# A change to a kernel

A Trainium2 kernel in Tile. Each change is traced through the code before it is run; then its result is given, and at the end why.

## The inputs

From the reference program:

~~~python
D_MODEL = 1024
BATCH = 1
SEQ = 512
DEPTH = 2
N_MIXERS = 2
RMS_EPS = 1e-6
ROPE_THETA = 10000.0
Q_BLOCK = 128
MAX_POS_OFFSET = 4096
DA_HEADS = 8
DA_QK_DIM = 64
DA_V_DIM = 2 * DA_QK_DIM
DA_WIDTH = DA_HEADS * DA_V_DIM
MLA_HEADS = 8
MLA_Q_LORA = 384
MLA_KV_LORA = 256
MLA_NOPE = 128
MLA_ROPE = 64
MLA_V = 128
MLA_WIDTH = MLA_HEADS * MLA_V
MLA_IN = MLA_Q_LORA + MLA_KV_LORA + MLA_ROPE + MLA_WIDTH
DEPTH_2 = 1
D_MIX = D_MODEL
HEAD_DIM = 64
D_ATTN = D_MIX // 2
N_HEADS = D_ATTN // HEAD_DIM
D_CONV = D_MIX - D_ATTN
D_IN = 3 * D_ATTN + 2 * D_CONV
CONV_WIDTH = 31
DILATED_BRANCHES = ((128, 1), (512, 4), (2048, 16))
ATTN_BLOCK = 128
N_GROUPS = 4
EXPERTS_PER_GROUP = 8
N_EXPERTS = N_GROUPS * EXPERTS_PER_GROUP
TOP_K_INNER = 2
D_EXPERT = D_MODEL // 2
MOE_BLOCK = 256
NORM_EPS = 1e-6
N_MOD = 6
_drawn_inputs = setup_inputs
def setup_inputs(seed=0):
    out = dict(first_inputs(seed))
    for name, value in second_inputs(seed + 1).items():
        if name != "x":
            out[name + "_2"] = value
    return out
def setup_inputs(seed=0):
    import zlib
    import numpy as np
    out = dict(_drawn_inputs(seed))
    spreads = {}
    factors = {'norm_g0': 4.371,
     'lam_q1': 4.156,
     'lam_k1': 5.876,
     'lam_q2': 8.0,
     'lam_k2': 8.0,
     'subln_g': 5.071,
     'ada_b1': 3.972,
     'norm_g1': 7.307,
     'q_a_norm_g': 8.0,
     'kv_a_norm_g': 6.588,
     'b_mod_2': 4.143,
     'g_norm1_2': 8.0,
     'conv_b_2': 8.0,
     'conv_ln_g_2': 8.0,
     'conv_ln_b_2': 8.0,
     'g_norm2_2': 4.768,
     'b_router_group_2': 5.712,
     'b_router_expert_2': 8.0}
    for name, (base, spread) in spreads.items():
        noise = np.random.default_rng([zlib.crc32(name.encode()), seed]).standard_normal(out[name].shape)
        drawn = base * np.exp(spread * noise) if base else spread * noise
        out[name] = __import__('jax').numpy.asarray(drawn.astype(out[name].dtype))
    for name, factor in factors.items():
        out[name] = (out[name] * factor).astype(out[name].dtype)
    return out
~~~

## The kernel

This version passes the check below. Parts that the changes do not touch are left out, as marked.

~~~python
import math
from contextlib import ExitStack
import numpy as np
import concourse.bass as bass
import concourse.tile as tile
from concourse import mybir
from concourse._compat import with_exitstack
from concourse.masks import make_identity
F32 = mybir.dt.float32
F32R = mybir.dt.float32r
I32 = mybir.dt.int32
AF = mybir.ActivationFunctionType
# ... lines 13 to 15 left out
P = 128
D = 1024
S = 512
KT = D // P
TT = S // P
# ... lines 21 to 33 left out
def packed_constants():
# ... lines 35 to 46 left out
    for j in range(2):
        for i in range(TT):
            k[:, K_AID + 4 * j + i] = j * S + i * P + np.arange(P) + 1
    half = 32
    inv = np.power(10000.0, -np.arange(half) / half).astype(np.float32)
    k[:, K_INV] = np.tile(inv, 4)
    for i in range(8):
        k[np.arange(P), K_DIAG + i * P + np.arange(P)] = -8.0 * 2.0 ** -(i + 1)
    return k
class Block:
    def __init__(self, ctx, tc, I, out):
        self.tc, self.nc, self.I, self.out = tc, tc.nc, I, out
        self.const = ctx.enter_context(tc.tile_pool(name="const", bufs=1))
        self.ps = ctx.enter_context(tc.tile_pool(name="ps", bufs=1, space=PSUM))
        self.dram = ctx.enter_context(tc.tile_pool(name="dram", bufs=1, space=bass.MemoryType.DRAM))
        self.later = []
# ... lines 63 to 69 stand in the diff
        self.win = [mybir.EngineType.Activation, mybir.EngineType.DVE]
    def bank(self, tag, bufs):
        return self.ps.tile([P, 512], F32, tag=tag, bufs=bufs, name="ps_" + tag)
    def mm(self):
        return self.bank("mm", 4)
    def sc(self):
        return self.bank("sc", 2)
    def tp(self):
        return self.bank("tp", 1)
    def pv(self):
        return self.bank("pv", 1)
    def ring(self):
        self.nring += 1
        more = self.wr2 is not None and self.nring % (self.nraw + 4) >= self.nraw
        pool, bufs = (self.wr2, 4) if more else (self.wr, self.nraw)
        return pool.tile([P, 1024], F32, tag="raw", name="raw", bufs=bufs)
    def load_raw(self, src):
        dims = list(src.shape[1:])
        raw = self.ring()
# ... lines 89 to 98 left out
    def split_w(self, raw, perm=None):
        nc = self.nc
        kt, n = raw.shape[1:]
        hi = self.wr.tile([P, 512], F32R, tag="hi", name="hi")[:, :kt * n].rearrange("p (k n) -> p k n", k=kt)
        lo = self.wr.tile([P, 512], F32R, tag="lo", name="lo")[:, :kt * n].rearrange("p (k n) -> p k n", k=kt)
        if perm is None:
            nc.scalar.copy(hi, raw)
            nc.gpsimd.tensor_tensor(lo, raw, hi, op=ALU.subtract)
        else:
            m, t, i = perm
            r = raw.rearrange("p k (m t i) -> p k m t i", m=m, t=t)
            for j in range(t):
                f = lambda x: x[:, :, j * m * i:(j + 1) * m * i].rearrange("p k (m i) -> p k m i", m=m)
                nc.scalar.copy(f(hi), r[:, :, :, j])
                nc.gpsimd.tensor_tensor(f(lo), r[:, :, :, j], f(hi), op=ALU.subtract)
        return hi, lo
    def weights(self, src, perm=None, seen=None):
        kt = src.shape[1]
        n = int(np.prod(src.shape[2:]))
        big, small = max(1, 1024 // n), max(1, 512 // n)
        for k0 in range(0, kt, big):
            kb = min(big, kt - k0)
            raw = self.load_raw(src[:, k0:k0 + kb])
            for k1 in range(0, kb, small):
# ... lines 123 to 125 left out
                hi, lo = self.split_w(raw[:, k1:k1 + kn, :], perm)
                yield k0 + k1, kn, hi, lo
    def proj_f(self, tiles, src, rhs, perm=None, seen=None):
        nc = self.nc
        kt = src.shape[1]
        w = int(np.prod(src.shape[2:])) // len(tiles)
        for k0, kn, hi, lo in self.weights(src, perm, seen):
            for i, t in enumerate(tiles):
                for k in range(kn):
                    rh, rl = rhs(k0 + k)
                    wh, wl = hi[:, k, i * w:(i + 1) * w], lo[:, k, i * w:(i + 1) * w]
                    first, last = k0 + k == 0, k0 + k == kt - 1
# ... lines 138 to 141 left out
    def scaled(self, pool, A):
        nc = self.nc
        hh = pool.tile([P, KT, S], F32R, tag="hh", name="xh")
        hl = pool.tile([P, KT, S], F32R, tag="hl", name="xl")
# ... lines 146 to 150 left out
    def proj_x(self, src, rhs, B):
# ... lines 152 to 160 left out
        self.drain(self.proj_f(t, src, rhs, seen=seen))
# ... lines 162 to 164 left out
    def proj_t(self, tiles, src, lhs):
        nc = self.nc
        kt = src.shape[1]
        for t in tiles:
            nc.tensor.matmul(t, self.zrow[:, 0:P], self.zrow, start=True, stop=True)
        for k0, kn, hi, lo in self.weights(src):
            for tt in range(TT):
                o = tiles[tt // 2][:, (tt % 2) * 256:(tt % 2) * 256 + 256]
                for k in range(kn):
                    xh, xl = lhs(k0 + k)
                    xh, xl = xh[:, tt * P:(tt + 1) * P], xl[:, tt * P:(tt + 1) * P]
                    wh, wl = hi[:, k, :], lo[:, k, :]
# ... lines 177 to 180 left out
    def acc_t(self, tiles, wts, kt, lhs):
        nc = self.nc
        for tt in range(TT):
            o = tiles[tt // 2][:, (tt % 2) * 256:(tt % 2) * 256 + 256]
            for k in range(kt):
                xh, xl = lhs(k)
                xh, xl = xh[:, tt * P:(tt + 1) * P], xl[:, tt * P:(tt + 1) * P]
                wh, wl = wts(k)
# ... lines 189 to 192 left out
    def split_x(self, hi, lo, src, lo_eng=None):
        nc = self.nc
        nc.scalar.copy(hi, src)
        (lo_eng or nc.vector).tensor_tensor(lo, src, hi, op=ALU.subtract)
    def split_p(self, hi, lo, src, parts=None):
# ... lines 198 to 202 left out
    def setup(self):
        nc, I, const = self.nc, self.I, self.const
        self.ident = const.tile([P, P], F32, name="ident")
# ... lines 206 to 214 left out
        self.silu = [const.tile([P, KT], F32, name=f"silu{i}") for i in range(2)]
        def columns(pool, names, dma, name):
            rows = []
            prow = pool.tile([P, P], F32, name=name)
            at = 0
# ... lines 220 to 321 left out
    def square(self, acc, t, scale=1.0, tag="acc0", bufs=1, add=None, sq=None):
# ... lines 323 to 330 left out
        (add or nc.vector).tensor_tensor(acc, acc, sq, op=ALU.add)
# ... lines 332 to 334 left out
        for i, acc in enumerate(accs):
# ... lines 336 to 341 left out
    def rstd(self, acc, n, eps=EPS, sums=None):
        V = self.nc.vector
# ... lines 344 to 354 left out
        for tt in range(TT):
# ... lines 356 to 359 left out
        V = self.nc.vector
# ... lines 361 to 366 left out
        for _ in range(3):
# ... lines 368 to 371 left out
    def make_h(self, pool, src, rstd, A, B):
        h, steps = self.h_steps(pool, src, rstd, A, B)
        self.drain(steps)
        return h
    def h_steps(self, pool, src, rstd, A, B):
        nc = self.nc
        hh = pool.tile([P, KT, S], F32R, tag="hh", name="hh")
        hl = pool.tile([P, KT, S], F32R, tag="hl", name="hl")
        def steps():
# ... lines 381 to 388 left out
    def rope(self, a, b, rows, pool, twice=False):
# ... lines 390 to 400 left out
        hl = pool.tile([P, 3, 1024], F32R, tag="rhl", name="rhl", bufs=1)
# ... lines 402 to 417 left out
        for kt in range(nk):
# ... lines 419 to 421 left out
    def residual(self, parts, src, gate, x, done=None, early=False, last=None):
        nc = self.nc
        def product(t, w, rhs, ks, start, stop):
            for f2 in range(2):
                for k in ks:
                    rh, rl = rhs(k)
                    wh, wl = (a[:, k, f2 * P:(f2 + 1) * P] for a in w)
                    nc.tensor.matmul(t[f2], wh, rh, start=start and k == ks[0], stop=False)
                    nc.tensor.matmul(t[f2], wh, rl, start=False, stop=False)
                    nc.tensor.matmul(t[f2], wl, rh, start=False, stop=stop and k == ks[-1])
# ... lines 432 to 445 left out
        for half in range(2):
# ... lines 447 to 471 left out
        I = self.I
# ... lines 473 to 480 left out
    def drain(*gens):
        for g in gens:
            for _ in g:
                pass
# ... lines 485 to 498 left out
        while name not in self.mods:
# ... lines 500 to 502 left out
        for _ in range(n):
# ... lines 504 to 512 left out
        for _ in steps:
# ... lines 514 to 527 left out
    def layer0(self):
        nc, tc, I = self.nc, self.tc, self.I
        w = I["w_in0"].rearrange("(k p) f -> p k f", p=P)
        with tc.tile_pool(name="da", bufs=1) as pl, tc.tile_pool(name="dar", bufs=2) as pr:
            units = [{} for _ in range(4)]
            h = self.first_unit(units[0], w, pl, pr)
            with tc.tile_pool(name="sp", bufs=1, side="right") as self.sp:
                self.drain(self.more)
# ... lines 536 to 545 left out
            A = self.affine(self.col["norm_g1"], self.mod("ada1")[:, 8:16], "A1")
# ... lines 547 to 552 left out
        self.acc = [None] if scale is None else [None, None]
# ... lines 554 to 567 left out
    def x_norm(self, out):
        self.drain(out)
# ... lines 570 to 574 left out
        self.rx = self.tmp.tile([P, 512], F32, tag="on", name="rx", bufs=1)
# ... lines 576 to 589 left out
    def da_rope(self, U, part, t, pr):
        hl = self.rope(t[0], t[1], P, pr, twice=(part == 1))
# ... lines 592 to 601 left out
    def first_unit(self, U, w, pl, pr):
        nc, I = self.nc, self.I
        V = nc.vector
        ada = self.const.tile([P, 16], F32, name="ada0")
        A = self.const.tile([P, KT], F32, name="A0")
# ... lines 607 to 609 left out
        h, steps = self.h_steps(pl, self.xT, self.rstd0, A, ada)
# ... lines 611 to 615 left out
        rows = {}
# ... lines 617 to 650 left out
        for j in range(4):
# ... lines 652 to 657 left out
            for part in range(2):
                hi, lo = self.split_w(rqk[:, :, 256 * part:256 * part + 256], (4, 2, 32))
                for i in range(2):
                    for k in range(2):
                        rh, rl = h(2 * j + k)
                        wh, wl = hi[:, k, i * P:(i + 1) * P], lo[:, k, i * P:(i + 1) * P]
                        t, first, last = qk[part][i], j + k == 0, 2 * j + k == KT - 1
# ... lines 665 to 667 left out
            hi, lo = self.split_w(rv[:, j % 2 * 2:j % 2 * 2 + 2, :])
            for tt in range(TT):
                o = vt[tt // 2][:, (tt % 2) * 256:(tt % 2) * 256 + 256]
                for k in range(2):
                    xh, xl = (x[:, tt * P:(tt + 1) * P] for x in h(2 * j + k))
                    wh, wl = hi[:, k, :], lo[:, k, :]
# ... lines 674 to 693 left out
        for kt in range(4):
# ... lines 695 to 698 left out
    def da_att(self, U, u, pl, pr):
# ... lines 700 to 732 left out
        def finish(i):
# ... lines 734 to 743 left out
            if qt == 3:
                o = out["o"]
                on = self.tmp.tile([P, 512], F32, tag="on", name="on", bufs=1)
                acc = self.square(None, o, tag="acc1")
                y = []
                def norm():
                    y.append(self.rstd(acc, 128, sums=sums[hd]))
                    self.drain(U["z"])
                    nc.vector.scalar_tensor_tensor(on, o, self.subg, U["zs"][:, hd, :], op0=ALU.mult, op1=ALU.mult)
                def gated():
                    nc.vector.tensor_tensor(on, on, self.rspread(y[0]), op=ALU.mult)
                    self.split_x(oh[:, hd, :], ol[:, hd, :], on)
# ... lines 756 to 764 left out
    def layer1(self):
        nc, tc, I = self.nc, self.tc, self.I
        w = I["w_in1"].rearrange("(k p) f -> p k f", p=P)
        self.phase = 1
        with tc.tile_pool(name="la", bufs=1) as pl:
# ... lines 770 to 775 left out
            rr = rope.enter_context(tc.tile_pool(name="lrope", bufs=2, side="right"))
            with tc.tile_pool(name="lraw", bufs=1) as pr:
                for name, c0, n, g in (("c", 384, 2, "kv_a_norm_g"), ("q", 0, 3, "q_a_norm_g")):
# ... lines 779 to 786 left out
                    for i in range(0, n if name == "q" else 0, 2):
                        m = min(2, n - i)
                        t = [self.mm() for _ in range(m)]
                        self.drain(self.proj_f(t, w[:, :, c0 + i * P:c0 + (i + m) * P], h))
# ... lines 791 to 794 left out
                    if name == "q":
                        t = self.mm()
                        self.drain(self.proj_f([t], w[:, :, 640:704], h))
# ... lines 798 to 809 left out
                    if name == "q":
# ... lines 811 to 813 left out
                        self.drain(units[0]["z"])
                    lat[name] = lambda k, lh=lh, ll=ll: (lh[:, k, :], ll[:, k, :])
            with ExitStack() as st:
                prs = [st.enter_context(tc.tile_pool(name="lar0", bufs=1))]
                for g in range(2):
                    a, b = self.mm(), self.mm()
                    self.drain(self.proj_f([a, b], wq[:, :, 4 * g:4 * g + 4, 128:192], lat["q"], perm=(4, 2, 32)))
                    hl = self.rope(a, b, P, rr)
                    for m in range(4):
                        self.move_q(qps[:, 4 * g + m, :], hl[32 * m:32 * m + 32])
                self.drain(self.la_proj(units[0], 0, lat, pl, prs[0]))
                self.pull_mods(2)
                rope.close()
                prs.append(st.enter_context(tc.tile_pool(name="lar1", bufs=1)))
# ... lines 828 to 838 left out
                self.drain(self.la_out(units[3], 3, self.x_done(None, self.col["final_norm_g"], prs[0])))
    def la_proj(self, U, hp, lat, pl, pr):
        nc, I = self.nc, self.I
# ... lines 842 to 870 left out
    def la_att(self, U, hp, kps, pl, pr):
# ... lines 872 to 898 left out
        def finish(i):
# ... lines 900 to 909 left out
            if qt == 3:
                self.drain(U["z"])
                on = self.tmp.tile([P, 512], F32, tag="on", name="on", bufs=1)
# ... lines 913 to 917 left out
    def block2(self):
        nc, tc, I = self.nc, self.tc, self.I
        w = I["w_in_2"][0].rearrange("(k p) f -> p k f", p=P)
        wo = I["w_out_2"][0]
        V = nc.vector
# ... lines 923 to 930 left out
        rx = self.tmp.tile([P, 512], F32, tag="on", name="rx", bufs=1)
        nc.scalar.copy(rx, self.rspread(y12))
        A = self.affine(self.col["g_norm1_2"], self.mod("mod0")[:, 8:16], "A2")
        V.tensor_tensor(A, A, g, op=ALU.mult)
        hp = self.hp
        with tc.tile_pool(name="dl", bufs=1) as pl, tc.tile_pool(name="dlr", bufs=2) as pr:
# ... lines 937 to 957 left out
            self.drain(self.conv_in(0, y, w, h, pl, pr))
            for c in (1, 2, 3):
                self.mix(self.conv_in(c, y, w, h, pl, pr), 2.6)
                self.drain(conv[c - 1])
# ... lines 962 to 975 left out
            self.drain(conv)
# ... lines 977 to 980 left out
            parts = [(0, lambda k: (oh[:, k, :], ol[:, k, :]))]
# ... lines 982 to 1003 left out
        for _ in att:
# ... lines 1005 to 1034 left out
        acc = self.mm()
# ... lines 1036 to 1044 left out
        acc = self.mm()
# ... lines 1046 to 1058 left out
        yh = pl.tile([P, 8, 512], F32R, tag="hh", name="yh")
        yl = pl.tile([P, 8, 512], F32R, tag="hl", name="yl")
# ... lines 1061 to 1065 left out
            th = self.tmp.tile([P, 512], F32, tag="on", name="th", bufs=1)
# ... lines 1067 to 1080 left out
    def dl_qk(self, U, j, w, h, pl, pr):
# ... lines 1082 to 1084 left out
        for part in range(2):
            t = self.mm()
            yield from self.proj_f([t], w[:, :, part * 512 + j * P:part * 512 + j * P + P], h)
            hl = pr.tile([P, 3, 512], F32R, tag="dhl", name="dhl")
# ... lines 1089 to 1098 left out
    def dl_att(self, U, j, o_parts, pr, dist, cnt, diag):
# ... lines 1100 to 1125 left out
        def finish(i):
# ... lines 1127 to 1135 left out
            self.transpose_p(pp.pop(i), nk, ph[:, :nk, qc], pq[:, :nk, qc])
            if qt % 2:
                for kt in range(nk):
                    q0 = P if kt == qt else 0
                    oc = o[:, qt // 2 * 256 + q0:qt // 2 * 256 + 256]
                    a, b = vh[:, kt, :], vl[:, kt, :]
                    nc.tensor.matmul(oc, a, ph[:, kt, q0:], start=(kt == 0), stop=False)
                    nc.tensor.matmul(oc, a, pq[:, kt, q0:], start=False, stop=False)
                    nc.tensor.matmul(oc, b, ph[:, kt, q0:], start=False, stop=(kt == qt))
            if qt == 3:
                r = slice(64 * m, 64 * m + 64)
                self.split_x(oh[r], ol[r], o[r, :])
        yield from self.pipeline(8, score, soft, finish)
    def router_weights(self, pl):
        nc, I, const = self.nc, self.I, self.const
        self.A3 = self.affine(self.col["g_norm2_2"], self.mod("mod2")[:, 0:8], "A3")
        wr = pl.tile([P, 2, KT, 36], F32, name="wrt")
# ... lines 1153 to 1158 left out
        col = lambda c: c.unsqueeze(2).broadcast_to([P, KT, 36])
        nc.vector.tensor_tensor(wb, w, col(self.mod("mod1")[:, 8:16]), op=ALU.mult)
        nc.vector.tensor_tensor(w, w, col(self.A3), op=ALU.mult)
        t = self.tp()
        for k in range(KT):
            nc.tensor.matmul(t[:, 0:36], self.ones[1], wb[:, k, :], start=(k == 0), stop=(k == KT - 1))
        nc.vector.tensor_tensor(self.lb, self.lb, t[:, 0:36], op=ALU.add)
        self.lw = w
    def logits(self, k):
        nc = self.nc
        if k == 0:
            self.lg = self.sc()
            nc.tensor.matmul(self.lg, self.zrow[:, 0:P], self.zrow, start=True, stop=True)
        for tt in range(TT):
            nc.tensor.matmul(self.lg[:, tt * 36:tt * 36 + 36], self.xT[:, k, tt * P:(tt + 1) * P], self.lw[:, k, :],
                             start=False, stop=(k == KT - 1), skip_group_check=True)
    def route(self, pl, rp):
        nc, const = self.nc, self.const
        V = nc.vector
# ... lines 1178 to 1192 stand in the diff
            n[0] += 1
            return pool.tile(shape, F32, name=f"r{n[0]}")
        def bc(a, shape):
            return a.broadcast_to(shape)
        T3 = [P, TT, 32]
        L = new([P, TT, 36], pl)
        V.tensor_tensor(L, self.lg[:, :TT * 36].rearrange("p (t f) -> p t f", t=TT), bc(y.unsqueeze(2), [P, TT, 36]),
                        op=ALU.mult)
        V.tensor_tensor(L, L, bc(self.lb.unsqueeze(1), [P, TT, 36]), op=ALU.add)
        G, E = L[:, :, 0:4], L[:, :, 4:36]
        def first_max(src, w, oh):
            m, b, eq = new([P, TT], pl), new([P, TT], pl), new([P, TT, w])
# ... lines 1205 to 1211 left out
        gm, _ = first_max(G, 4, og)
        off = new([P, TT, 4])
        V.tensor_scalar(off, og, 1.0, HUGE, op0=ALU.subtract, op1=ALU.mult)
# ... lines 1215 to 1231 left out
        pp = self.sc()
# ... lines 1233 to 1238 left out
        V.reduce_sum(rk, t4, axis=AX.X)
        V.tensor_scalar(rb, rk, 63.5, 1.0 / 128.0, op0=ALU.subtract, op1=ALU.mult)
        V.tensor_scalar(rb, rb, MAGIC, None, op0=ALU.add)
        V.tensor_scalar(rb, rb, MAGIC, None, op0=ALU.subtract)
# ... lines 1243 to 1258 left out
    def slots_of(self, rp, bc, K, R):
        nc, V = self.nc, self.nc.vector
        G, gm, m, b, oh, C, ls, rk = (R[x] for x in ("G", "gm", "m", "b", "oh", "C", "ls", "rk"))
        n = [0]
        def new(shape):
            n[0] += 1
            return rp.tile(shape, F32, name=f"s{n[0]}")
# ... lines 1266 to 1269 left out
        V.tensor_tensor(gd, G, bc(gm.unsqueeze(2), [P, TT, 4]), op=ALU.subtract)
        nc.scalar.activation(gd, gd, AF.Exp)
        V.reduce_sum(pg, gd, axis=AX.X)
        V.reciprocal(pg, pg)
        e2 = new([P, TT])
        V.tensor_tensor(e2, m[1], m[0], op=ALU.subtract)
        nc.scalar.activation(e2, e2, AF.Exp)
        r = new([P, TT])
        V.tensor_scalar(r, e2, 1.0, None, op0=ALU.add)
# ... lines 1279 to 1315 left out
        V.tensor_tensor(b7, i7, bc(end.unsqueeze(1), [1, 7, 32]), op=ALU.is_lt)
        V.tensor_tensor(a7, a7, b7, op=ALU.mult)
# ... lines 1318 to 1320 left out
        V.tensor_scalar(b7, i7, 128.0, 128.0, op0=ALU.mult, op1=ALU.add)
        V.tensor_tensor(b7, b7, bc(s32.unsqueeze(1), [1, 7, 32]), op=ALU.add)
        V.tensor_tensor(b7, b7, a7, op=ALU.mult)
# ... lines 1324 to 1338 left out
        pos, ov, an, sl, blk = (new([P, 2, TT]) for _ in range(5))
        V.tensor_tensor(pos, rk, st, op=ALU.subtract)
        tiles_over(ov, pos, [P, 2, TT])
        V.scalar_tensor_tensor(sl, ov, -128.0, pos, op0=ALU.mult, op1=ALU.add)
        V.tensor_scalar(an, ov, 0.0, None, op0=ALU.is_gt)
        V.tensor_tensor(bs, bs, ov, op=ALU.add)
        V.tensor_tensor(bs, bs, eid, op=ALU.subtract)
        V.scalar_tensor_tensor(bs, bs, 31.0, an, op0=ALU.add, op1=ALU.mult)
        V.tensor_tensor(blk, eid, bs, op=ALU.add)
        tb = self.sc()
        for j in range(2):
            os_ = rp.tile([P, TT, P], F32, tag="os", name="os", bufs=1)
            V.tensor_tensor(os_, bc(K(K_IOTA, 128).unsqueeze(1), [P, TT, P]), bc(sl[:, j, :].unsqueeze(2), [P, TT, P]),
                            op=ALU.is_equal)
            obk = rp.tile([P, TT, 40], F32, tag="obk", name="obk", bufs=1)
            V.tensor_tensor(obk, bc(K(K_IOTA, 40).unsqueeze(1), [P, TT, 40]),
                            bc(blk[:, j, :].unsqueeze(2), [P, TT, 40]), op=ALU.is_equal)
            vals = rp.tile([P, TT, 2, 40], F32, tag="vals", name="vals", bufs=1)
# ... lines 1357 to 1361 left out
        V.tensor_copy(self.slot_w, tb[:, 40:80])
        em_ = new([P, 40])
        V.tensor_scalar(em_, tb[:, 0:40], 0.0, 65536.0, op0=ALU.is_equal, op1=ALU.mult)
        V.scalar_tensor_tensor(self.slots, tb[:, 0:40], -1.0, em_, op0=ALU.add, op1=ALU.add)
    def h2_rows(self, y):
        nc = self.nc
        rp = self.right.enter_context(self.tc.tile_pool(name="rt0", bufs=1, side="right"))
        dg = rp.tile([P, KT, P], F32, name="dga")
        for k in range(KT):
            nc.scalar.activation(dg[:, k, :], self.ident, AF.Copy, scale=self.A3[:, k:k + 1])
        brow = rp.tile([P, D], F32, name="brow")
        self.row(brow, self.mod("mod1")[:, 8:16])
        for tt in range(TT):
            ht = rp.tile([P, D], F32, tag="htok", name="htok", bufs=4)
            for f in range(2):
                t = self.mm()
                for k in range(4):
                    nc.tensor.matmul(t[:, k * P:(k + 1) * P], self.xT[:, 4 * f + k, tt * P:(tt + 1) * P],
                                     dg[:, 4 * f + k, :], start=True, stop=True)
                fs = slice(f * 512, f * 512 + 512)
                if f and tt < 2:
                    nc.vector.scalar_tensor_tensor(ht[:, fs], t, y[:, tt:tt + 1], brow[:, fs], op0=ALU.mult, op1=ALU.add)
                else:
# ... lines 1385 to 1398 stand in the diff
        plan = [(0, c) for c in ("g0", "u0", "g1", "u1")]
        for e in range(32):
            nxt = [] if e == 31 else [(e + 1, c) for c in ("g0", "u0", "g1", "u1")]
            if e == 30:
                plan += nxt + [(e, "d0"), (e, "d1")]
            else:
                plan += nxt[0:2] + [(e, "d0")] + nxt[2:3] + [(e, "d1")] + nxt[3:4]
        with tc.tile_pool(name="moe", bufs=1) as pl, ExitStack() as st:
            self.mraw = [st.enter_context(tc.tile_pool(name="mraw", bufs=1))]
            self.loaded, self.split = {}, {}
            def stream():
                for e, c in plan:
                    self.loaded[e, c] = self.load_m(I[names[c[0]]][0, e], c)
                    yield
            self.loads = stream()
            next(out)
            for _ in range(self.npre):
                next(self.loads)
            self.drain(out)
# ... lines 1418 to 1423 left out
            self.gt2 = pl.tile([P, D], F32, name="gt2")
            self.mhl = st.enter_context(tc.tile_pool(name="mhl", bufs=self.nmhl))
            with tc.tile_pool(name="rt", bufs=1) as rp:
                rest = self.route(pl, rp)
                self.split = {(0, "g0"): list(self.halves(0, "g0"))}
                for _ in range(self.nmraw[0] - self.npre):
                    next(self.loads)
                self.right.close()
            pr = st.enter_context(tc.tile_pool(name="moeh", bufs=1, side="right"))
            hs = pr.tile([P, KT, 2 * S + P], F32, name="hs", bufs=1)
            self.mraw.append(st.enter_context(tc.tile_pool(name="mraw2", bufs=1)))
            with tc.tile_pool(name="moer", bufs=2) as pr:
                self.mr, self.late = pr, {}
                rows = self.sort_rows(hs, pl, pr)
                next(rows)
                nc.gpsimd.memset(hs[:, :, 2 * S:], 0.0)
                cur = self.gate_up(0, hs[:, :, 0:P], pr)
                with tc.tile_pool(name="rl", bufs=1, side="right") as rp:
                    rest(rp)
                for _ in cur[0]:
# ... lines 1444 to 1477 stand in the diff
        raw = self.raw_tile(self.nload % sum(self.nmraw) >= self.nmraw[0])
# ... lines 1479 to 1485 stand in the diff
        hi = self.mhl.tile([P, 1024], F32R, tag="hi", name="mhi")
        lo = self.mhl.tile([P, 1024], F32R, tag="lo", name="mlo")
        hi = hi.rearrange("p (k n) -> p k n", k=raw.shape[1])
        lo = lo.rearrange("p (k n) -> p k n", k=raw.shape[1])
        nc.scalar.copy(hi, raw)
        nc.vector.tensor_tensor(lo, raw, hi, op=ALU.subtract)
        return hi, lo
    def chunk(self, e, c):
        while (e, c) not in self.loaded:
            next(self.loads)
        return self.loaded.pop((e, c))
    def sort_rows(self, hs, pl, pr):
        nc = self.nc
        def gather(b, gx):
            nc.gpsimd.indirect_dma_start(out=gx, out_offset=None, in_=self.h2d[:, :],
                                         in_offset=bass.IndirectOffsetOnAxis(ap=self.order[:, b:b + 1], axis=0),
                                         bounds_check=S - 1, oob_is_err=False)
        def turn(b, gx):
# ... lines 1504 to 1511 stand in the diff
        gx = {}
        def get(b):
            if b < 2 or b > 5:
                gx[b] = pl.tile([P, D], F32, tag="y", name="gx", bufs=2)
            elif b < 4:
                gx[b] = raw[:, b % 2 * D:b % 2 * D + D]
            else:
                g = pr.tile([P, KT, P], F32R, tag=("gh", "gl")[b % 2], name="gx")
                gx[b] = g.rearrange("p k s -> p (k s)").bitcast(F32)
            gather(b, gx[b])
        raw = self.raw_tile(1)
        for b in range(6):
            get(b)
        for b in range(8):
            turn(b, gx.pop(b))
            if b < 2:
                get(b + 6)
            yield
    def halves(self, e, c):
        if (e, c) in self.split:
            yield from self.split.pop((e, c))
        elif e == "v":
# ... lines 1534 to 1542 stand in the diff
            k = raw.shape[1] // 2
            for half in range(2):
                yield self.split_m(raw[:, k * half:k * half + k, :])
    def gate_up(self, e, win, pr):
        nc = self.nc
        gh = pr.tile([P, KT, P], F32R, tag="gh", name="gh")
        gl = pr.tile([P, KT, P], F32R, tag="gl", name="gl")
        self.split_x(gh, gl, win)
        acc = [self.mm(), self.mm()]
        def steps():
            for c in ("g0", "u0", "g1", "u1"):
                a = acc[c[0] == "u"]
                for half, (hi, lo) in enumerate(self.halves(e, c)):
                    for k in range(2):
                        kt = 4 * int(c[1]) + 2 * half + k
                        nc.tensor.matmul(a, gh[:, kt, :], hi[:, k, :], start=(kt == 0), stop=False)
                        nc.tensor.matmul(a, gl[:, kt, :], hi[:, k, :], start=False, stop=False)
                        nc.tensor.matmul(a, gh[:, kt, :], lo[:, k, :], start=False, stop=(kt == KT - 1))
                    yield
        return steps(), acc
    def hidden(self, acc, sw, pr):
        hid = pr.tile([P, 512], F32, tag="hid", name="hid", bufs=1)
        self.nc.scalar.activation(hid, acc[0], AF.Silu)
        self.nc.vector.scalar_tensor_tensor(hid, hid, sw, acc[1], op0=ALU.mult, op1=ALU.mult)
        return hid
    def hidden_t(self, hid, pr, tags=("hdh", "hdl"), n=4):
# ... lines 1569 to 1575 stand in the diff
    def down(self, e, h, slot, pr):
        nc = self.nc
        hh, hl = h
        acc = [self.sc(), self.sc()]
        for c in ("d0", "d1"):
            for k, (hi, lo) in enumerate(self.halves(e, c)):
                kt = 2 * int(c[1]) + k
                for f in range(2):
                    wh, wl = hi[:, 0, f * 512:f * 512 + 512], lo[:, 0, f * 512:f * 512 + 512]
                    nc.tensor.matmul(acc[f], hh[:, kt, :], wh, start=(kt == 0), stop=False)
# ... lines 1586 to 1591 stand in the diff
            if e == 31:
                self.add_sums(0)
            yh, yl = (self.mr.tile([P, KT, P], F32R, tag=t, name=t).rearrange("p k s -> p (k s)") for t in ("gh", "gl"))
            for f, fs in enumerate(halves):
                nc.vector.tensor_tensor(y[:, fs], acc[f], self.gt2[:, fs], op=ALU.mult)
                self.split_x(yh[:, fs], yl[:, fs], y[:, fs])
            self.late[e] = yh, yl
            if e == 31:
                self.add_sums(1)
# ... lines 1601 to 1607 stand in the diff
    def row(self, dst, col):
        nc = self.nc
        for half in range(2):
            t = self.mm()
            for k in range(4):
                c = 4 * half + k
                nc.tensor.matmul(t[:, k * P:(k + 1) * P], col[:, c:c + 1].broadcast_to([P, P]), self.ident,
                                 start=True, stop=True)
            nc.scalar.copy(dst[:, half * 512:half * 512 + 512], t)
    def overflow(self, hs, pl, pr):
        nc, tc, I = self.nc, self.tc, self.I
        cur = pl.tile([P, 2, 8], F32, name="ovcur")
        nc.vector.tensor_copy(cur[:, 0, :], self.slots[:, 32:40])
        nc.vector.tensor_copy(cur[:, 1, :], self.slot_w[:, 32:40])
        own = pl.tile([1, 2, 8], I32, name="ovown")
        nc.vector.tensor_copy(own[:, 0, :], self.ov_e)
        nc.vector.tensor_copy(own[:, 1, :], self.starts[:, 32:40])
        nxt = pl.tile([P, 2, 8], F32, name="ovnxt")
        nown = pl.tile([1, 2, 8], I32, name="ovnown")
        it = pl.tile([P, 1], I32, name="ovit")
        total = nc.values_load(self.ov_e[0:1, 7:8], min_val=0, max_val=7)
        with tc.For_i(0, total, 1):
            e = nc.sync.value_load(own[0:1, 0, 0:1], min_val=0, max_val=31)
            r = nc.values_load(own[0:1, 1, 0:1], engines=self.win, min_val=0, max_val=2 * S)
            nc.vector.tensor_copy(it, cur[:, 0, 0:1])
            self.ov_w = {n: I[w][0, bass.ds(e, 1)][0] for n, w in
                         (("g", "w_exp_gate_2"), ("u", "w_exp_up_2"), ("d", "w_exp_down_2"))}
            steps, acc = self.gate_up("v", hs[:, :, bass.ds(r, P)], pr)
            self.drain(steps)
            hh = self.hidden_t(self.hidden(acc, cur[:, 1, 0:1], pr), pr)
            self.drain(self.down("v", hh, it, pl))
            nc.vector.tensor_copy(nxt[:, :, 0:7], cur[:, :, 1:8])
            nc.vector.tensor_copy(cur[:, :, 0:7], nxt[:, :, 0:7])
# ... lines 1641 to 1656 stand in the diff
    def final(self, pl):
        nc = self.nc
        V = nc.vector
        halves = [slice(f * 512, f * 512 + 512) for f in range(2)]
        ss = pl.tile([P, TT, 2], F32, name="fss")
        banks = [self.mm, self.mm, self.mm, self.mm, self.tp, self.pv, self.sc, self.sc]
        total = []
# ... lines 1664 to 1670 stand in the diff
                for i, y in enumerate(self.late[e]):
                    nc.tensor.matmul(total[2 * tt + f], self.to_tok[e][:, tt, :], y[:, fs], start=False,
                                     stop=(e == LATE[-1] and i == 1))
        def squares(tt):
            for f, fs in enumerate(halves):
                nc.scalar.activation(self.ys[tt][:, 1, fs], total[2 * tt + f], AF.Square, accum_out=ss[:, tt, f:f + 1])
        def finish(t0):
            v = pl.tile([P, 2], F32, name=f"fv{t0}")
            V.tensor_tensor(v, ss[:, t0:t0 + 2, 0], ss[:, t0:t0 + 2, 1], op=ALU.add)
            V.tensor_scalar(v, v, 1.0 / D, EPS, op0=ALU.mult, op1=ALU.add)
            r = self.rsqrt(v, 2, f"f{t0}", pl)
            for tt in (t0, t0 + 1):
                for f, fs in enumerate(halves):
                    o = self.ys[tt][:, 0, fs]
                    V.scalar_tensor_tensor(o, total[2 * tt + f], r[:, tt - t0:tt - t0 + 1], self.gfin[:, fs],
                                           op0=ALU.mult, op1=ALU.mult)
                    nc.sync.dma_start(self.out[0, tt * P:(tt + 1) * P, fs], o)
        begin(0)
        rows(0, LATE[0])
        rows(0, LATE[1])
# ... lines 1691 to 1693 left out
        rows(1, LATE[0])
        rows(1, LATE[1])
        squares(1)
        begin(2)
        rows(2, LATE[0])
        rows(2, LATE[1])
# ... lines 1700 to 1703 left out
        rows(3, LATE[0])
        rows(3, LATE[1])
        squares(3)
        finish(2)
    def token_map(self, pl):
        nc, V = self.nc, self.nc.vector
        self.to_tok = {}
        z = pl.tile([P, D], F32, tag="y", name="zero", bufs=2)
# ... lines 1712 to 1725 left out
    def run(self):
        tc = self.tc
        self.right = ExitStack()
        with self.right, tc.tile_pool(name="tiny", bufs=4) as self.tiny:
            xp = self.right.enter_context(tc.tile_pool(name="xt", bufs=1, side="right"))
            self.tmp = self.right.enter_context(tc.tile_pool(name="tmp", bufs=2, side="right"))
            self.xT = xp.tile([P, KT, S], F32, name="xT")
            self.md = self.right.enter_context(tc.tile_pool(name="md", bufs=1, side="right"))
            with ExitStack() as self.right2:
                self.experts(self.dense())
    def start(self):
        nc, I = self.nc, self.I
# ... lines 1738 to 1740 left out
        for tt in range(TT):
# ... lines 1742 to 1748 left out
        for tt in range(TT):
            for f in range(2):
                fs = slice(f * 512, f * 512 + 512)
# ... lines 1752 to 1761 left out
        self.rstd0 = self.tmp.tile([P, 512], F32, tag="on", name="rstd0", bufs=1)
        nc.vector.tensor_copy(self.rstd0, r)
    def dense(self):
# ... lines 1765 to 1767 left out
        with tc.tile_pool(name="rope", bufs=1) as self.rp, tc.tile_pool(name="wr", bufs=3) as self.wr:
            with tc.tile_pool(name="wr2", bufs=1) as self.wr2:
                with tc.tile_pool(name="sp", bufs=1, side="right") as self.sp:
# ... lines 1771 to 1789 left out
    arrays, I = {}, {}
# ... lines 1791 to 1793 left out
        I[name] = nc.dram_tensor(f"in_{name}_dram", a.shape, mybir.dt.from_np(a.dtype), kind="ExternalInput").ap()
# ... lines 1795 to 1802 left out
~~~

## The check

Each version is built for the chip and then run in the instruction-level simulator with its race detector on. The run must end, and the outputs must be finite and agree with the reference within bounds. A version can fail by a data race, a semaphore race, a deadlock, NaN or inf, wrong values, a read of memory that it has not written, or a refusal by the build. The simulator fills memory that was never written with NaN and refuses most reads of bytes that still belong to an earlier tile. Tile gives a tile its slot at its first write; tiles of one tag take their slots in the order in which the code first writes them, while other ready work may be reordered; a deadlock over slots is found when the kernel is built. The race detector takes semaphore waits and drains, with what follows from them, as order. Queue order serves between TensorE's matmuls and transposes, except in the row-tile case below; on another engine it does not order a compute instruction's write after an earlier compute instruction's read, whatever the distance. It also counts as data races, when nothing orders them, two engines on one PSUM bank and 32-partition quadrant, reads included; two matmuls from different row tiles of one tiling mode into one bank and quadrant; and two Pool instructions in which different Q7 cores both read or both write the same 16 partitions, the cores being counted from each operand's start partition. A wait on an engine's compute instruction covers its earlier compute instructions. Most reads of SBUF or PSUM bytes last written under another tensor's name are refused, padding included.

## Change 1, to the kernel above

~~~diff
--- before.py
+++ after.py
@@ -63,7 +63,7 @@
         self.phase = 0
         self.wr2, self.nring = None, 0
         self.mods = {}
-        self.nmraw, self.npre, self.nmhl, self.nload = (8, 1), 7, 3, 0
+        self.nmraw, self.npre, self.nmhl, self.nload = (8, 1), 7, 4, 0
         self.p0, self.m0, self.r0 = (4.0, 5.0, 4.8, 1.2), (1.3, 0.7, 0.9, 0.31), (0.35, 0.25, 0.2, 0.0)
         self.p1, self.m1, self.r1 = (2.8, 3.2, 5.8, 2.2), (0.9, 1.2, 1.3, 0.8), (0.35, 0.4, 0.35, 0.02)
         self.p2, self.m2 = (3.2, 1.8, 1.6, 0.0), (1.0, 1.1)
@@ -1178,15 +1178,15 @@
         K = lambda a, n: self.kc[:, a - K_TRI:a - K_TRI + n]
         self.h2d = self.dram.tile([S, D], F32, name="h2d")
         self.yd = self.dram.tile([2 * S, D], F32, name="yd")
-        self.xtok = pl.tile([P, TT, D], F32, name="xtok")
+        self.xd = self.dram.tile([S, D], F32, name="xd")
         self.order = const.tile([P, 8], I32, name="order")
         self.starts = const.tile([1, 40], I32, name="starts")
         self.slots = const.tile([P, 40], I32, name="slots")
         self.slot_w = const.tile([P, 40], F32, name="slotw")
         self.ov_e = const.tile([1, 8], I32, name="ove")
         y = self.y3
-        self.h2_rows(y)
-        self.x_rows()
+        rp0 = self.h2_rows(y)
+        self.x_rows(rp0)
         self.row(self.gt2, self.mod("mod2")[:, 8:16])
         n = [0]
         def new(shape, pool=rp):
@@ -1385,14 +1385,17 @@
                     nc.scalar.activation(ht[:, fs], t, AF.Copy, scale=y[:, tt:tt + 1])
                     nc.gpsimd.tensor_tensor(ht[:, fs], ht[:, fs], brow[:, fs], op=ALU.add)
             nc.sync.dma_start(self.h2d[tt * P:(tt + 1) * P, :], ht)
-    def x_rows(self):
+        return rp
+    def x_rows(self, rp):
         nc = self.nc
         for tt in range(TT):
+            xt = rp.tile([P, D], F32, tag="htok", name="xtok", bufs=4)
             for half in range(2):
                 t = self.mm()
                 for k in range(4):
                     nc.tensor.transpose(t[:, k * P:(k + 1) * P], self.xT[:, 4 * half + k, tt * P:(tt + 1) * P], self.ident)
-                nc.scalar.copy(self.xtok[:, tt, half * 512:half * 512 + 512], t)
+                nc.scalar.copy(xt[:, half * 512:half * 512 + 512], t)
+            nc.sync.dma_start(self.xd[tt * P:(tt + 1) * P, :], xt)
     def experts(self, out):
         nc, tc, I = self.nc, self.tc, self.I
         names = {"g": "w_exp_gate_2", "u": "w_exp_up_2", "d": "w_exp_down_2"}
@@ -1444,34 +1447,120 @@
                     next(rows, None)
                 self.drain(rows)
                 self.token_map(pl)
-                for e in range(32):
-                    if e == 6:
-                        for _ in range(3):
-                            next(self.loads)
-                        self.overflow(hs, pl, pr)
-                    if e == 31:
-                        self.drain(self.loads)
-                        self.load_sums()
-                    hid = self.hidden(cur[1], self.slot_w[:, e:e + 1], pr) if e < 31 else None
-                    nxt = None
-                    if e < 31:
-                        r = nc.values_load(self.starts[0:1, e + 1:e + 2], engines=self.win, min_val=0, max_val=2 * S)
-                        nxt = self.gate_up(e + 1, hs[:, :, bass.ds(r, P)], pr)
-                    more = iter(nxt[0] if nxt else ())
-                    next(more, None)
-                    next(more, None)
-                    hh = self.hidden_t(hid, pr) if e < 31 else last
-                    next(more, None)
-                    next(more, None)
-                    if e == 30:
-                        self.drain(more)
-                        last = self.hidden_t(self.hidden(nxt[1], self.slot_w[:, 31:32], pr), pr, ("gh", "gl"), KT)
-                    for _ in self.down(e, hh, self.slots[:, e:e + 1], pl):
-                        next(more, None)
-                    self.drain(more)
-                    cur = nxt
+                self.stream_experts(cur[1], hs, pl, pr)
                 self.final(pl)
             st.close()
+    def pin(self):
+        bb = self.nc.cur_bb
+        if self.pinned[0] is not bb:
+            self.pinned = [bb, len(bb.bb.instructions), {}]
+            return
+        _, at, last = self.pinned
+        traced = bb.bb.instructions
+        for ins in traced[at:]:
+            if ins.engine in (mybir.EngineType.PE, mybir.EngineType.Activation, mybir.EngineType.DVE):
+                if ins.engine in last:
+                    self.tc.add_manual_dep(ins, last[ins.engine].name, mybir.DependencyInfo(
+                        mybir.DependencyClass.NoSync, mybir.DependencyReason.DATA), reason="program order")
+                last[ins.engine] = ins
+        self.pinned[1] = len(traced)
+    def stream_experts(self, acc, hs, pl, pr):
+        nc = self.nc
+        self.pinned = [None, 0, {}]
+        rows, accs, hid, hdt, dacc = {}, {0: acc}, {}, {}, {}
+        chunks = {"g": ("g0", "u0", "g1", "u1"), "d": ("d0", "d1")}
+        def window(e):
+            r = nc.values_load(self.starts[0:1, e:e + 1], engines=self.win, min_val=0, max_val=2 * S)
+            gh = pr.tile([P, KT, P], F32R, tag="gh", name="gh")
+            gl = pr.tile([P, KT, P], F32R, tag="gl", name="gl")
+            self.split_x(gh, gl, hs[:, :, bass.ds(r, P)])
+            rows[e] = gh, gl
+        def silu(e):
+            hid[e] = pr.tile([P, 512], F32, tag="hid", name="hid", bufs=1)
+            nc.scalar.activation(hid[e], accs[e][0], AF.Silu)
+        def gated(e):
+            if e not in hid:
+                silu(e)
+            nc.vector.scalar_tensor_tensor(hid[e], hid[e], self.slot_w[:, e:e + 1], accs.pop(e)[1], op0=ALU.mult,
+                                           op1=ALU.mult)
+        def turn(e):
+            t = hdt[e] = self.tp()
+            for k in range(4):
+                nc.tensor.transpose(t[:, k * P:(k + 1) * P], hid[e].rearrange("t (p k) -> t k p", k=4)[:, k, :],
+                                    self.ident)
+        def parts(e):
+            tags, n = (("gh", "gl"), KT) if e == 31 else (("hdh", "hdl"), 4)
+            hh, hl = (pr.tile([P, n, P], F32R, tag=t, name=t, bufs=2 if n == KT else 1)[:, 0:4, :] for t in tags)
+            self.split_x(hh, hl, hdt[e].rearrange("p (k s) -> p k s", k=4))
+            hdt[e] = hh, hl
+        def step(kind, e, j):
+            def mms(hi, lo):
+                if kind == "g":
+                    if j == 0:
+                        accs[e] = [self.mm(), self.mm()]
+                    gh, gl = rows[e]
+                    a = accs[e][chunks["g"][j // 2][0] == "u"]
+                    for k in range(2):
+                        kt = 4 * (j // 4) + 2 * (j % 2) + k
+                        nc.tensor.matmul(a, gh[:, kt, :], hi[:, k, :], start=(kt == 0), stop=False)
+                        nc.tensor.matmul(a, gl[:, kt, :], hi[:, k, :], start=False, stop=False)
+                        nc.tensor.matmul(a, gh[:, kt, :], lo[:, k, :], start=False, stop=(kt == KT - 1))
+                else:
+                    if j == 0:
+                        dacc[e] = [self.sc(), self.sc()]
+                    hh, hl = hdt[e]
+                    for f in range(2):
+                        wh, wl = hi[:, 0, f * 512:f * 512 + 512], lo[:, 0, f * 512:f * 512 + 512]
+                        nc.tensor.matmul(dacc[e][f], hh[:, j, :], wh, start=(j == 0), stop=False)
+                        nc.tensor.matmul(dacc[e][f], hl[:, j, :], wh, start=False, stop=False)
+                        nc.tensor.matmul(dacc[e][f], hh[:, j, :], wl, start=False, stop=(j == 3))
+            return (e, chunks[kind][j // 2], j % 2), mms
+        def run(prog):
+            steps = [x[0] for x in prog if not callable(x)]
+            made, at = [], 0
+            for x in prog:
+                if callable(x):
+                    x()
+                else:
+                    while at < len(steps) and at < steps.index(x[0]) + self.nmhl:
+                        e, c, half = steps[at]
+                        if half == 0:
+                            made.extend(self.halves(e, c)) if (e, c) in self.split else self.take(e, c)
+                        if (e, c) in self.taken:
+                            k = self.taken[e, c].shape[1] // 2
+                            made.append(self.split_m(self.taken[e, c][:, k * half:k * half + k, :]))
+                        at += 1
+                        self.pin()
+                    x[1](*made.pop(0))
+                self.pin()
+        def period(e):
+            g = lambda j: step("g", e + 1, j)
+            d = lambda j: step("d", e, j)
+            prog = [lambda: gated(e), g(0), g(1), lambda: turn(e), g(2), lambda: parts(e), g(3)]
+            if e < 30:
+                prog += [d(0), g(4), lambda: window(e + 2), d(1), g(5), lambda: silu(e + 1), d(2), g(6), d(3),
+                         lambda: self.product(e, dacc.pop(e), pl), g(7)]
+                return prog
+            f = lambda j: step("d", 31, j)
+            return prog + [g(4), g(5), lambda: silu(31), g(6), g(7), d(0), lambda: gated(31), d(1), lambda: turn(31), d(2),
+                           lambda: parts(31), d(3), f(0), lambda: self.product(30, dacc.pop(30), pl), f(1), f(2), f(3),
+                           lambda: self.product(31, dacc.pop(31), pl)]
+        self.taken = {}
+        window(1)
+        prog = []
+        for e in range(6):
+            prog += period(e)
+        run(prog)
+        for _ in range(3):
+            next(self.loads)
+        self.overflow(hs, pl, pr)
+        prog = []
+        for e in range(6, 30):
+            prog += period(e)
+        prog += [self.load_sums] + period(30)
+        run(prog)
+    def take(self, e, c):
+        self.taken[e, c] = self.chunk(e, c)
     def raw_tile(self, i):
         return self.mraw[i].tile([P, 2048], F32, tag="raw", name="mraw", bufs=self.nmraw[i])
     def load_m(self, w, c):
@@ -1479,7 +1568,7 @@
         self.nload += 1
         k, i = (2, int(c[1])) if c[0] == "d" else (4, int(c[1]))
         raw = raw.rearrange("p (k n) -> p k n", k=k)
-        self.nc.sync.dma_start(raw, w[i * k * P:(i + 1) * k * P, :].rearrange("(k p) f -> p k f", p=P))
+        self.nc.sync.dma_start(raw, w.rearrange("(p k) f -> p k f", p=P)[:, i * k:(i + 1) * k, :])
         return raw
     def split_m(self, raw):
         nc = self.nc
@@ -1504,8 +1593,8 @@
             for half in range(2):
                 t = self.tp() if half else self.pv()
                 for k in range(4):
-                    nc.tensor.transpose(t[:, k * P:(k + 1) * P], gx[:, (4 * half + k) * P:(4 * half + k + 1) * P],
-                                        self.ident)
+                    nc.tensor.transpose(t[:, k * P:(k + 1) * P],
+                                        gx.rearrange("t (p k) -> t k p", k=KT)[:, 4 * half + k, :], self.ident)
                 dst = hs[:, 4 * half:4 * half + 4, b * P:(b + 1) * P]
                 tv = t.rearrange("p (k s) -> p k s", k=4)
                 (nc.scalar.copy if half else nc.vector.tensor_copy)(dst, tv)
@@ -1534,9 +1623,9 @@
             for half in range(2):
                 raw = self.mhl.tile([P, 1024], F32R, tag="hi", name="vraw").bitcast(F32)
                 k = 1 if c[0] == "d" else 2
-                r = (2 * int(c[1]) + half) * k * P
+                r = (2 * int(c[1]) + half) * k
                 raw = raw.rearrange("p (k n) -> p k n", k=k)
-                self.nc.sync.dma_start(raw, self.ov_w[c[0]][r:r + k * P, :].rearrange("(k p) f -> p k f", p=P))
+                self.nc.sync.dma_start(raw, self.ov_w[c[0]].rearrange("(p k) f -> p k f", p=P)[:, r:r + k, :])
                 yield self.split_m(raw)
         else:
             raw = self.chunk(e, c)
@@ -1569,7 +1658,7 @@
         nc = self.nc
         t = self.tp()
         for k in range(4):
-            nc.tensor.transpose(t[:, k * P:(k + 1) * P], hid[:, k * P:(k + 1) * P], self.ident)
+            nc.tensor.transpose(t[:, k * P:(k + 1) * P], hid.rearrange("t (p k) -> t k p", k=4)[:, k, :], self.ident)
         hh, hl = (pr.tile([P, n, P], F32R, tag=t, name=t, bufs=2 if n == KT else 1)[:, 0:4, :] for t in tags)
         self.split_x(hh, hl, t.rearrange("p (k s) -> p k s", k=4))
         return hh, hl
@@ -1586,6 +1675,9 @@
                     nc.tensor.matmul(acc[f], hl[:, kt, :], wh, start=False, stop=False)
                     nc.tensor.matmul(acc[f], hh[:, kt, :], wl, start=False, stop=(kt == 3))
                 yield
+        self.product(e, acc, pr, slot)
+    def product(self, e, acc, pr, slot=None):
+        nc = self.nc
         y = pr.tile([P, D], F32, tag="y", name="y", bufs=2)
         halves = [slice(f * 512, f * 512 + 512) for f in range(2)]
         if e in LATE:
@@ -1601,7 +1693,7 @@
             return
         for f, fs in enumerate(halves):
             nc.scalar.copy(y[:, fs], acc[f])
-        self.scatter(slot, y)
+        self.scatter(self.slots[:, e:e + 1] if slot is None else slot, y)
     def scatter(self, slot, y):
         self.nc.gpsimd.indirect_dma_start(out=self.yd[:, :], out_offset=bass.IndirectOffsetOnAxis(ap=slot, axis=0),
                                           in_=y, in_offset=None, bounds_check=2 * S - 1, oob_is_err=False)
@@ -1641,16 +1733,22 @@
             nc.vector.tensor_copy(nown[:, :, 0:7], own[:, :, 1:8])
             nc.vector.tensor_copy(own[:, :, 0:7], nown[:, :, 0:7])
     def load_sums(self):
+        self.drain(self.loads)
         self.ys = []
         for tt in range(TT):
             y = self.raw_tile(0).rearrange("p (j f) -> p j f", j=2)
             for j in range(2):
                 self.nc.sync.dma_start(y[:, j], self.yd[j * S + tt * P:j * S + (tt + 1) * P, :])
             self.ys.append(y)
+        self.xtok = []
+        for t in (0, 2):
+            x = self.raw_tile(0).rearrange("p (j f) -> p j f", j=2)
+            self.nc.sync.dma_start(x, self.xd[t * P:(t + 2) * P, :].rearrange("(j p) f -> p j f", p=P))
+            self.xtok += [x[:, 0], x[:, 1]]
         self.gfin = self.raw_tile(0)[:, 0:D]
         self.nc.sync.dma_start(self.gfin, self.I["g_final_2"].unsqueeze(0).broadcast_to([P, D]))
     def add_sums(self, tt):
-        V, y, x = self.nc.vector, self.ys[tt], self.xtok[:, tt, :]
+        V, y, x = self.nc.vector, self.ys[tt], self.xtok[tt]
         V.tensor_tensor(y[:, 0], y[:, 0], y[:, 1], op=ALU.add)
         V.tensor_tensor(y[:, 0], y[:, 0], self.gt2, op=ALU.mult)
         V.tensor_tensor(x, x, y[:, 0], op=ALU.add)
@@ -1664,7 +1762,7 @@
         def begin(tt):
             for fs in halves:
                 t = banks.pop(0)()
-                nc.tensor.matmul(t, self.ident, self.xtok[:, tt, fs], start=True, stop=False)
+                nc.tensor.matmul(t, self.ident, self.xtok[tt][:, fs], start=True, stop=False)
                 total.append(t)
         def rows(tt, e):
             for f, fs in enumerate(halves):
~~~

### Trace

1. Hunks in order.
 - `nmhl` 3 to 4: one more slot for `hi` and `lo`, 4 KiB each per partition, so 8 KiB more.
 - `route`: the SBUF tile `xtok` (4 x 4 KiB = 16 KiB) leaves `pl`; DRAM `xd` replaces it. `h2_rows` returns its pool and `x_rows` takes it.
 - `x_rows`: tag `htok`, 4 slots, a DMA to `xd`.
 - `experts`: the 32-trip loop goes and `stream_experts` comes, with `pin`, `run`, `take` and tags `gh`, `gl`, `hid`, `hdh`, `hdl`, banks `mm`, `sc`, `tp`.
 - `load_m`, `turn` in `sort_rows`, `halves`, `hidden_t`: row order `(k p)` becomes `(p k)`.
 - `down` is split into `down` and `product`.
 - `load_sums`: drains loads and loads `xtok` from `xd` into two raw tiles. `add_sums` and `begin` index a list.

2. Row permutation: do both sides of each contraction agree? Gate/up: `w.rearrange("(p k) f -> p k f", p=P)[:, i*k:(i+1)*k, :]` needs a global k. For gate rows 1024/128 = 8 k values, k=4 per chunk, i in 0..1, so partition p at kt holds row 8p+kt. `turn` takes `gx.rearrange("t (p k) -> t k p", k=KT)[:, 4 * half + k, :]`, column 8p+kt. They agree. Down: 512 rows, 4 k values, row 4p+kt; `hid.rearrange("t (p k) -> t k p", k=4)` gives column 4p+k. They agree. Overflow: r = (2*c+half)*k with k 2 or 1 selects the same global kt. The memset of `hs` beyond 2S does not depend on the order. Values hold.

3. `xd`: who writes it before the read? `x_rows` stores all four 128-row blocks, and `load_sums` reads rows 0-255 and 256-511 as `(j p)`, giving `xtok[tt]` = block tt. `htok` has 4 slots for 8 tiles; each is released by its DMA, so it cycles. The pool `rt0` stays in `self.right`, closed after `route`. Tile orders DRAM tile accesses by its dependency tracking. Closed.

4. `load_sums` slots: pool 0 of `raw` has 8. It takes 4 `ys`, 2 for x, 1 for `gfin`: 7. The drained loads come before them in code, and their splits wait on nothing that reads `ys`, since `add_sums` first runs in `product` with e == 31, after `f(3)`. The `yd` reads follow `product(29)`'s scatter in the program; 30 and 31 go through `late`. No cycle seen.

5. Order of chunks: `plan` for e < 30 is g0, u0, d0, g1, d1, u1. The period emits g(0..3), d(0), g(4), d(1), g(5), d(2), g(6), d(3), g(7): first uses g0, u0, d0, g1, d1, u1. For 30: g0, u0, g1, u1, then d0, d1 of 30, then of 31, as in `plan`. `chunk` therefore never holds many unused raw tiles.

6. Split lookahead: `at < steps.index(x[0]) + self.nmhl` makes splits i..i+3 before the matmuls of i. Split i+3 takes the slot of i-1, whose matmuls are already emitted. With 4 slots, pinned order on ACT and DVE does not block it. With 3 slots it would; `nmhl` is 4. Closed.

7. PSUM: `accs[e+1]` takes two `mm` banks at g(0), while `gated(e)` popped the other two just before. Gate accumulation ends at j=5 (kt = 4+2+1 = 7), and `silu(e + 1)` comes after g(5) in program order. Later g(6), g(7) write the up bank, a different one. `dacc` takes both `sc` banks at d(0); the earlier pair was read by the previous `product`. `turn` holds `tp` until `parts`. Consistent.

8. `gh`/`gl` in `moer`, 2 slots: rows[e+1] and rows[e+2] are live together in a period; rows[e] had its last matmul one period before. At the end: rows[31], `parts(31)`, then yh/yl of 30 takes rows[31]'s slot after g(7), and of 31 takes that of `parts(31)` after f(3). Fits.

9. `hid`: `hid[e] = pr.tile([P, 512], F32, tag="hid", name="hid", bufs=1)`, one slot. Within a run, `silu(e + 1)` writes the next `hid` after `turn(e)` transposed the former one, so the slot passes on. What is live between the two runs? The first run covers `for e in range(6)`, periods 0 to 5. Period 5 has e < 30, so it includes `lambda: silu(e + 1)`, that is `silu(6)`: hid[6] takes the single slot. Its remaining accessors are `gated(6)`, which rereads and rewrites it, and the transposes of `turn(6)`; both are in period 6, emitted by the second run.

10. Between the runs stands `self.overflow(hs, pl, pr)`. Its body has `hh = self.hidden_t(self.hidden(acc, cur[:, 1, 0:1], pr), pr)`, and `hidden` does `hid = pr.tile([P, 512], F32, tag="hid", name="hid", bufs=1)`. Is the pool the same? `stream_experts(cur[1], hs, pl, pr)` is called with `pr` from `tc.tile_pool(name="moer", bufs=2) as pr`, and passes that `pr` on. Same pool, same tag, one slot.

11. Can the loop's `hid` get a slot? First writes go in code order: hid[6] by `silu(6)`, then the overflow tile by `nc.scalar.activation(hid, acc[0], AF.Silu)` inside `tc.For_i(0, total, 1)`, then hid[7]. The overflow tile needs the release of hid[6], which depends on `turn(6)`, traced after the loop. Instructions after the loop cannot run before it. Could the loop be skipped because `total` is 0 at run time? The slot is assigned at build, so the trip count does not help. In the old loop at e == 6, `hidden` for expert 6 was called after `self.overflow`, so no `hid` was live there. The new early `silu` opened this.

12. Other tiles across the loop: accs[6] holds two `mm` banks, and overflow's `gate_up` takes the other two; rows[7] holds one `gh`/`gl` slot and overflow takes the other; `mhl` has nothing pending, as `made` is emptied. Only `hid` has no room.

13. `pin`: edges from each PE, ACT, DVE instruction to the one before in the same block, reset when `cur_bb` changes. The direction of `add_manual_dep` is read as a later instruction depending on the earlier one; the internals are not shown. Engines stay in code order, which by steps 6 to 8 is feasible inside a run.

14. Weighing: data values, PSUM and DRAM accesses trace well. The one fault is the single `hid` slot held by hid[6] across the overflow loop that wants it too. It holds on every schedule and shows when slots are assigned in the build, before any simulation. The forecast is a deadlock over slots.

Verdict before the run: it deadlocks (chance of passing: 5 in 100).

### Result

The version deadlocked.

~~~text
DeadlockException: Deadlock detected!
Tile hid_11156 (needed by I-11021, BassTileLoopBlock from kernel.py::1721) is waiting for a slot of tag 'hid' (without tag= or offset=, a tile's tag is its name) of pool 'moer' (bufs=1); all of that tag's slots are held by hid_10956.
Tile mraw_11437 (needed by I-11438, InstDMACopy from kernel.py::1571) is waiting for a slot of tag 'raw' of pool 'mraw' (bufs=8); all of that tag's slots are held by mraw_10992, mraw_10994, mraw_10996, mraw_11268, mraw_11333, mraw_11367, mraw_11395, mraw_11420.
Tile mraw_11564 (needed by I-11565, InstDMACopy from kernel.py::1571) is waiting for a slot of tag 'raw' of pool 'mraw2' (bufs=1); all of that tag's slots are held by mraw_11306.
If the tiles on a line above must be live at the same time, raise bufs= for their tag or give some of them another tag.
  line 1897, in kernel: with tile.TileContext(nc) as tc:
~~~

## Trying a fix

Steps 9 to 11 found it: hid_10956 is hid[6] from `silu(6)` in period 5, and hid_11156 is the tile of the loop block I-11021. The repair can keep `hid` free across `overflow`; `gated(6)` already calls `silu` itself. The `raw` lines follow from the blocked loop.

~~~diff
--- before.py
+++ after.py
@@ -1539,5 +1539,6 @@
             prog = [lambda: gated(e), g(0), g(1), lambda: turn(e), g(2), lambda: parts(e), g(3)]
             if e < 30:
-                prog += [d(0), g(4), lambda: window(e + 2), d(1), g(5), lambda: silu(e + 1), d(2), g(6), d(3),
+                early = [] if e == 5 else [lambda: silu(e + 1)]
+                prog += [d(0), g(4), lambda: window(e + 2), d(1), g(5)] + early + [d(2), g(6), d(3),
                          lambda: self.product(e, dacc.pop(e), pl), g(7)]
                 return prog
~~~

Period 5 now leaves no `hid` behind: hid[5] ends with `turn(5)`, the loop's tile comes next, and `gated(6)` writes hid[6] after the loop. accs[6] keeps two of four `mm` banks, as the old loop did, and no SBUF is added. The risk is a second fault in what the build never reached, mainly the tail with `f(0)` before `product(30)` and the slots of `load_sums`; both trace without a cycle, so passing is likely. Chance of passing: 77 in 100.

The patched version passed the check.

The pass confirms that the early `silu(6)` was the fault, and that the `raw` lines named no separate one; the tail with `f(0)` before `product(30)` built and ran unchanged. The patch cures the fault for the check, but was not run on a chip. It gives up only the overlap of `silu(6)` with period 5. A second `hid` slot, or another tag for the loop's tile, is another place to mend, untried.

## Why change 1 failed

One slot of a tag is handed out in first-write order, and the next tile waits until the last use of the former one is done; the check's text gives the order and the message names the holder. The last readers of hid[6] are the transposes of `turn(6)`. They write a `tp()` tile, whose tag also has one slot, and the loop's `hidden_t` comes earlier in the code for that tag. So `turn(6)` must follow the loop, while the loop waits for `hid`. Before the change, `hidden` for expert 6 was called after `self.overflow`, which kept the slot free.

On a chip. The build stops while the instructions are being ordered, so no program exists and nothing reaches a chip.

The trace in hindsight. Steps 9 to 11 decided it. Step 11 is false where it says "Instructions after the loop cannot run before it". Raws such as mraw_11268 and mraw_11306, numbered above hid_11156, already hold slots while the loop block waits, and the loop takes nothing from the raw pools. The tie through the single `tp` slot does not need that claim. Step 6 is false in "With 3 slots it would": the lookahead is `+ self.nmhl`, so three slots give splits i to i+2, and split i+2 takes the slot of i-1. Step 13 is false where it gives an edge to each instruction: the first `pin` in a block only records the position and returns, so the instructions traced in that block before it get no edge. The trace named no second fault, and the run of the patched version showed none: it kept `load_sums` before `period(30)` and passed.

To carry over. When a change moves a tile's first write ahead of a `For_i` while its last use stays behind it, check whether the loop body takes a tile of the same tag and pool, and count that tag's slots.
